# A change to a kernel

A Trainium2 kernel in Tile. Each change is traced through the code before it is run; then its result is given, and at the end why.

## The inputs

From the reference program:

~~~python
D_MODEL = 2048
BATCH = 1
SEQ = 256
DEPTH = 1
HEAD_DIM = 128
A_HEADS = 4
A_WIDTH = A_HEADS * HEAD_DIM
A_BLOCK = 256
A_TOPK = 3
A_QCHUNK = 32
RPE_BUCKETS = 32
RPE_MAX_DIST = 128
B_HEADS = 4
B_DK = 128
B_DV = 256
B_KWIDTH = B_HEADS * B_DK
B_VWIDTH = B_HEADS * B_DV
B_LOWRANK = 16
B_GATE_NORM = 16.0
B_CHUNK = 64
C_GROUPS = 4
C_GROUP_DIM = 128
C_WIDTH = C_GROUPS * C_GROUP_DIM
C_CHUNK = 128
N_BRANCH = 3
D_FF = 4 * D_MODEL
EPS = 1e-6
NEG_INF = -1e30
IN_WIDTHS = (A_WIDTH, A_WIDTH, A_WIDTH, B_KWIDTH, B_KWIDTH, B_VWIDTH, B_VWIDTH, B_LOWRANK, C_WIDTH, C_WIDTH, D_MODEL, D_MODEL, D_MODEL)
IN_WIDTH = sum(IN_WIDTHS)
kernel_name = "hybrid_moba_gla_gmlp_block"
_first_inputs = setup_inputs
_narrow_inputs = setup_inputs
~~~

The reference program's inputs, by name, type and shape:

~~~text
x: float32 [1, 256, 2048]
rpe_table: float32 [32, 4]
norm1_g: float32 [1, 2048]
w_in: float32 [1, 2048, 11792]
q_norm_g: float32 [1, 128]
k_norm_g: float32 [1, 128]
gla_lr_w: float32 [1, 16, 512]
gla_lr_b: float32 [1, 512]
gla_out_g: float32 [1, 256]
sg_ln_g: float32 [1, 512]
sg_ln_b: float32 [1, 512]
sg_w: float32 [1, 4, 128, 128]
sg_b: float32 [1, 4, 128]
w_br_a: float32 [1, 512, 2048]
w_br_b: float32 [1, 1024, 2048]
w_br_c: float32 [1, 512, 2048]
w_o: float32 [1, 2048, 2048]
norm2_g: float32 [1, 2048]
w_ff1: float32 [1, 2048, 8192]
w_ff2: float32 [1, 8192, 2048]
~~~

## The kernel

This version passes the check below.

~~~python
import math
from contextlib import ExitStack
import numpy as np
import concourse.bass as bass
import concourse.tile as tile
from concourse import mybir
from concourse._compat import with_exitstack
from concourse.masks import make_identity
F32 = mybir.dt.float32
F32R = mybir.dt.float32r
I32 = mybir.dt.int32
AF = mybir.ActivationFunctionType
ALU = mybir.AluOpType
AX = mybir.AxisListType
P = 128
T = 256
NT = 2
D = 2048
KT = D // P
HD = 128
NH = 4
DV = 256
CH = 64
LR = 16
FF = 4 * D
NB = 32
EPS = 1e-6
NEG = -1e30
GW = 512
KQ = 2
KL = 4
XC = 512
ORDERED = {mybir.EngineType.PE, mybir.EngineType.Activation, mybir.EngineType.DVE, mybir.EngineType.SP}
NT4 = 8
C_QA, C_KA, C_VA = 0, 512, 1024
C_QB, C_KB, C_VB, C_RB = 1536, 2048, 2560, 3584
C_LR = 4608
C_VC = 4624 + 512
C_GATE = 5648
PADS = (56, 24, 56)
ORDER = "P0 P1 P2 S3 P4 S5 S6 P7".split()
ORDER_O = "P0 P1 P6 P7 S2 P4 S3 P5".split()
ORDER_G = "P0 P1 S2 S3 P4 S5 S6 P7".split()
def seven_of(order):
    return [int(c[1]) for c in order if c[0] == "S"]
def rpe_onehot():
    n = np.arange(T - 1, -1, -1)
    exact = NB // 2
    nf = np.maximum(n, 1).astype(np.float32)
    large = exact + (np.log(nf / exact) / math.log(128 / exact) * (NB - exact)).astype(np.int32)
    b = np.where(n < exact, n, np.minimum(large, NB - 1))
    return (np.arange(NB)[:, None] == b[None, :]).astype(np.float32)
@with_exitstack
def trunk(ctx: ExitStack, tc: tile.TileContext, x, rpe_table, norm1_g, w_in, q_norm_g, k_norm_g,
          gla_lr_w, gla_lr_b, gla_out_g, sg_ln_g, sg_ln_b, sg_w, sg_b, w_br_a, w_br_b, w_br_c,
          w_o, norm2_g, w_ff1, w_ff2, onehot, out):
    nc = tc.nc
    mm = nc.tensor.matmul
    cpool = ctx.enter_context(tc.tile_pool(name="cpool", bufs=1))
    acts = ctx.enter_context(tc.tile_pool(name="acts", bufs=1))
    gpool = ctx.enter_context(tc.tile_pool(name="gpool", bufs=1))
    cpool.tile([P, PADS[0]], F32, name="pad0")
    gpool.tile([P, PADS[1]], F32, name="pad1")
    rpad = ctx.enter_context(tc.tile_pool(name="rpad", bufs=1, side="right"))
    rpad.tile([P, PADS[2]], F32, name="pad2")
    w_ctx = tc.tile_pool(name="wpool", bufs=3, side="right")
    wpool = w_ctx.__enter__()
    early_ctx = tc.tile_pool(name="early", bufs=1)
    early = early_ctx.__enter__()
    psum = ctx.enter_context(tc.tile_pool(name="psum", bufs=8, space=bass.MemoryType.PSUM))
    dpool = ctx.enter_context(tc.tile_pool(name="dpool", bufs=1, space=bass.MemoryType.DRAM))
    def bank(name):
        return psum.tile([P, 512], F32, tag="ps", name=name)
    V_N2, V_Q, V_K, V_SB = 0, KT, KT + 1, KT + 2
    NV = V_SB + NH
    rows1 = early.tile([KT, P], F32, name="rows1")
    h = cpool.tile([P, NT, D], F32, name="h")
    ident = cpool.tile([P, P], F32, name="ident")
    make_identity(nc, ident)
    rows2 = early.tile([NV, P], F32, name="rows2")
    nc.gpsimd.dma_start(rows2[V_N2:V_N2 + KT, :], norm2_g.rearrange("o (k p) -> (o k) p", p=P))
    nc.gpsimd.dma_start(rows2[V_Q:V_Q + 1, :], q_norm_g)
    nc.gpsimd.dma_start(rows2[V_K:V_K + 1, :], k_norm_g)
    nc.gpsimd.dma_start(rows2[V_SB:V_SB + NH, :], sg_b[0])
    rpe = early.tile([NB, NH], F32, name="rpe")
    nc.gpsimd.dma_start(rpe, rpe_table)
    oneh = early.tile([NB, T], F32, name="oneh")
    nc.gpsimd.dma_start(oneh, onehot)
    lrwb = early.tile([LR + 1, 512], F32, name="lrwb")
    nc.gpsimd.dma_start(lrwb[:LR, :], gla_lr_w[0])
    nc.gpsimd.dma_start(lrwb[LR:LR + 1, :], gla_lr_b)
    og = early.tile([P, DV], F32, name="og")
    nc.gpsimd.dma_start(og, gla_out_g.to_broadcast([P, DV]))
    lng = early.tile([P, 512], F32, name="lng")
    nc.gpsimd.dma_start(lng, sg_ln_g.to_broadcast([P, 512]))
    lnb = early.tile([P, 512], F32, name="lnb")
    nc.gpsimd.dma_start(lnb, sg_ln_b.to_broadcast([P, 512]))
    sgw = early.tile([P, NH, P], F32, name="sgw")
    nc.gpsimd.dma_start(sgw, sg_w[0].rearrange("g t s -> t g s"))
    def tri(name, op, pat, cm):
        t = early.tile([P, P], F32, name=name)
        nc.gpsimd.memset(t, 1.0)
        nc.gpsimd.affine_select(out=t, in_=t, compare_op=op, fill=0.0, base=0,
                                pattern=[[pat, P]], channel_multiplier=cm)
        return t
    upper = tri("upper", ALU.is_ge, 1, -1)
    cum = tri("cum", ALU.is_ge, 1, -1)
    nc.gpsimd.memset(cum[0:CH, CH:P], 0.0)
    rest = tri("rest", ALU.is_gt, -1, 1)
    nc.gpsimd.memset(rest[CH:P, 0:CH], 0.0)
    cum_r = early.tile([P, P], F32R, name="cum_r")
    nc.gpsimd.tensor_copy(cum_r, cum)
    rest_r = early.tile([P, P], F32R, name="rest_r")
    nc.gpsimd.tensor_copy(rest_r, rest)
    cind = early.tile([P, 2], F32, name="cind")
    nc.gpsimd.memset(cind, 0.0)
    nc.gpsimd.memset(cind[0:CH, 0:1], 1.0)
    nc.gpsimd.memset(cind[CH:P, 1:2], 1.0)
    def v3(t, a):
        return t.rearrange("p (a b) -> p a b", a=a)
    pending = []
    def later(fn=None):
        pending.append(fn)
    def step():
        if pending:
            fn = pending.pop(0)
            if fn is not None:
                fn()
    def drain():
        while pending:
            step()
    def rsqrt(dst, a, shape):
        s = early.tile(shape, F32, tag=f"rs_s{shape[1]}", name="rs_s", bufs=2)
        nc.scalar.activation(s, a, AF.Sqrt)
        nc.vector.reciprocal(dst, s)
        t = early.tile(shape, F32, tag=f"rs_t{shape[1]}", name="rs_t", bufs=2)
        nc.vector.tensor_mul(t, dst, dst)
        nc.vector.tensor_mul(t, t, a)
        nc.vector.tensor_scalar(t, t, -0.5, 1.5, op0=ALU.mult, op1=ALU.add)
        nc.vector.tensor_mul(dst, dst, t)
    def split_ps(dst, ps, scale=None):
        hi, lo = dst[..., 0:T], dst[..., T:2 * T]
        if scale is None:
            nc.scalar.activation(hi, ps, AF.Copy)
            nc.vector.tensor_tensor(lo, ps, hi.bitcast(F32), ALU.subtract)
        else:
            n = scale.shape[1]
            for j in range(n):
                nc.scalar.activation(hi[:, j, :], ps[:, j, :], AF.Copy, scale=scale[:, j:j + 1])
            for j in range(n):
                nc.vector.scalar_tensor_tensor(lo[:, j, :], ps[:, j, :], scale[:, j:j + 1], hi[:, j, :].bitcast(F32),
                                               op0=ALU.mult, op1=ALU.subtract)
    def fetch(src, r0, c0, w, parts=1, half=None):
        raw = wpool.tile([P, KL, GW], F32, tag="wraw", name="wraw", bufs=3)
        per = KL // parts
        for j in range(0, KL, per):
            rj = r0 + j * P
            if half is not None and 2 * j == KL:
                half()
            nc.sync.dma_start(raw[:, j:j + per, :w],
                              src[rj:rj + per * P, c0:c0 + w].rearrange("(k p) c -> p k c", p=P))
        return raw
    def split_w(raw, j0, w, parts=1):
        hi = wpool.tile([P, KQ, GW], F32R, tag="whi", name="whi", bufs=3)
        lo = wpool.tile([P, KQ, GW], F32R, tag="wlo", name="wlo", bufs=3)
        per = KQ // parts
        for j in range(0, KQ, per):
            src = raw[:, j0 + j:j0 + j + per, :w]
            nc.scalar.activation(hi[:, j:j + per, :w], src, AF.Copy)
            nc.vector.tensor_tensor(lo[:, j:j + per, :w], src, hi[:, j:j + per, :w].bitcast(F32), ALU.subtract)
        return hi, lo
    def weights(src, r0, nk, c0, w):
        for l in range(0, nk, KL):
            raw = fetch(src, r0 + l * P, c0, w)
            for j in range(0, KL, KQ):
                yield split_w(raw, j, w)
    def products(ps, act, k0, q, nk, hi, lo, w):
        for tt in range(NT):
            for j in range(KQ):
                k = q * KQ + j
                xh = act[:, k0 + k, tt * P:(tt + 1) * P]
                xl = act[:, k0 + k, T + tt * P:T + (tt + 1) * P]
                mm(ps[tt][:, :w], xh, hi[:, j, :w], start=(k == 0), stop=False)
                mm(ps[tt][:, :w], xh, lo[:, j, :w], start=False, stop=False)
                mm(ps[tt][:, :w], xl, hi[:, j, :w], start=False, stop=(k == nk - 1))
    def group_a(src, r0, nk, c0, w, act, k0=0):
        ps = [bank(f"ga{tt}") for tt in range(NT)]
        for q, (hi, lo) in enumerate(weights(src, r0, nk, c0, w)):
            products(ps, act, k0, q, nk, hi, lo, w)
            step()
        return ps
    def transpose4(ps, srcs):
        for i, s in enumerate(srcs):
            nc.tensor.transpose(ps[:, i * P:(i + 1) * P], s, ident)
    def columns(rows, n, name):
        ps = bank("cols")
        nc.tensor.transpose(ps[:, :n], rows, ident[:n, :n])
        t = cpool.tile([P, n], F32, name=name)
        nc.vector.tensor_copy(t, ps[:, :n])
        return t
    g1 = []
    xT = acts.tile([P, KT, 2 * T], F32R, tag="act0", name="xT")
    yT = acts.tile([P, KT, 2 * T], F32R, tag="act1", name="yT")
    def xt_pair(kp):
        ps = bank("xt")
        transpose4(ps, [h[:, tt, (2 * kp + j) * P:(2 * kp + j + 1) * P] for j in range(2) for tt in range(NT)])
        split_ps(xT[:, 2 * kp:2 * kp + 2, :], v3(ps, 2), g1[0][:, 2 * kp:2 * kp + 2])
    def load_x(c0, c1):
        nc.sync.dma_start(h[:, :, c0:c1], x[0, :, c0:c1].rearrange("(t p) c -> p t c", p=P))
    rb = early.tile([NB, NH, P], F32, name="rb")
    def first_group(c0):
        with tc.manual_schedule(engines=ORDERED):
            ps = [bank(f"ga{tt}") for tt in range(NT)]
            wts = {}
            warm = early.tile([P, 1], F32, name="warm")
            nc.vector.memset(warm, 1.0)
            nc.scalar.activation(warm, warm, AF.Sqrt)
            load_x(0, 256)
            nc.sync.dma_start(rows1, norm1_g.rearrange("o (k p) -> (o k) p", p=P))
            g1.append(columns(rows1, KT, "g1"))
            for q in range(KT // KQ + 1):
                if q < KT // KQ:
                    if q == 0:
                        raw = fetch(w_in[0], 0, c0, 512, parts=KL, half=lambda: load_x(256, 512))
                    elif q % 2 == 0:
                        load_x(q * 256, q * 256 + 512)
                        raw = fetch(w_in[0], q * KQ * P, c0, 512, parts=2)
                    xt_pair(q)
                    wts[q] = split_w(raw, q % 2 * KQ, 512, parts=KQ)
                    if q >= 4:
                        squares(q - 4)
                if q:
                    products(ps, xT, 0, q - 1, KT, *wts.pop(q - 1), 512)
            stats()
            cols = columns(rows2, NV, "cols")
            nc.vector.tensor_copy(rb, rpe.rearrange("b (h o) -> b h o", o=1).to_broadcast([NB, NH, P]))
        return ps, cols
    br_ctx = tc.tile_pool(name="br", bufs=1)
    br = br_ctx.__enter__()
    def t4(name):
        return br.tile([P, 1024], F32, tag="t4", name=name, bufs=NT4)
    def mask4(m):
        return m.bitcast(I32).rearrange("p (o t) -> p o t", o=1).to_broadcast([P, NH, P])
    r = gpool.tile([P, NT], F32, name="r")
    rq = early.tile([P, NT], F32, name="rq")
    rh = early.tile([P, NT], F32, name="rh")
    ssq = early.tile([P, NT, D // XC], F32, name="ssq")
    def squares(c):
        for tt in range(NT):
            junk = early.tile([P, XC], F32, tag="junk", name="junk")
            nc.scalar.activation(junk, h[:, tt, c * XC:(c + 1) * XC], AF.Square, accum_out=ssq[:, tt, c:c + 1])
    def stats():
        a = early.tile([P, NT], F32, name="st_a")
        nc.vector.tensor_reduce(out=a, in_=ssq, axis=AX.X, op=ALU.add)
        nc.vector.tensor_scalar(a, a, 1.0 / D, EPS, op0=ALU.mult, op1=ALU.add)
        rsqrt(r, a, [P, NT])
        nc.vector.tensor_scalar(rq, r, HD ** -0.5, None, op0=ALU.mult)
        nc.vector.tensor_mul(rh, r, r)
        nc.vector.tensor_scalar(rh, rh, 1.0 / HD, None, op0=ALU.mult)
    bias = [br.tile([P, NH, (tt + 1) * P], F32, name=f"bias{tt}") for tt in range(NT)]
    BW = 3 * P
    def bias_rows():
        bdram = dpool.tile([P, NH, BW], F32, name="bdram")
        for hp in range(2):
            ps = bank("pbias")
            for j in range(2):
                mm(ps[:, j * T:(j + 1) * T], rb[:, 2 * hp + j, :], oneh, start=True, stop=True)
            brow = v3(t4("brow")[:, :2 * BW], 2)
            nc.vector.memset(brow[:, :, T:], NEG)
            nc.vector.tensor_copy(brow[:, :, :T], v3(ps, 2))
            nc.gpsimd.dma_start(bdram[:, 2 * hp:2 * hp + 2, :], brow)
        for tt in range(NT):
            nc.gpsimd.dma_start(bias[tt], bass.AP(tensor=bdram.tensor, offset=bdram.offset + T - 1 - tt * P,
                                                  ap=[[NH * BW - 1, P], [BW, NH], [1, (tt + 1) * P]]))
    qk = {}
    def qk_norm(which, pqk, vg):
        sq, s8 = t4("sq"), early.tile([P, NT * NH], F32, tag="s8", name="s8", bufs=2)
        for tt in range(NT):
            nc.scalar.activation(sq[:, tt * 512:(tt + 1) * 512], pqk[tt], AF.Square)
        nc.vector.tensor_reduce(out=s8, in_=v3(sq, NT * NH), axis=AX.X, op=ALU.add)
        for tt in range(NT):
            sl = s8[:, tt * NH:(tt + 1) * NH]
            nc.vector.tensor_scalar(sl, sl, rh[:, tt:tt + 1], EPS, op0=ALU.mult, op1=ALU.add)
        r8 = early.tile([P, NT * NH], F32, tag="r8", name="r8", bufs=2)
        rsqrt(r8, s8, [P, NT * NH])
        qn = t4("qn")
        for tt in range(NT):
            sl = r8[:, tt * NH:(tt + 1) * NH]
            nc.vector.tensor_scalar(sl, sl, r[:, tt:tt + 1], None, op0=ALU.mult)
            nc.vector.tensor_tensor(v3(qn[:, tt * 512:(tt + 1) * 512], NH), v3(pqk[tt], NH),
                                    sl.rearrange("p (h o) -> p h o", o=1).to_broadcast([P, NH, HD]), ALU.mult)
        qk[which] = dst = v3(t4(which), NH)
        def turn(tt):
            ps = bank("qkt")
            transpose4(ps, [qn[:, (tt * NH + hh) * P:(tt * NH + hh + 1) * P] for hh in range(NH)])
            nc.scalar.activation(dst[:, :, tt * P:(tt + 1) * P], v3(ps, NH), AF.Copy, scale=cols[:, vg:vg + 1])
        later()
        later(lambda: turn(0))
        later(lambda: turn(1))
    sc, pT = {}, {}
    def scores(qi):
        n = (qi + 1) * P
        sc[qi] = s = br.tile([P, NH, n], F32, name=f"sc{qi}") if qi == 0 else v3(t4("sc1"), NH)
        per = 512 // n
        for b in range(NH // per):
            ps = bank("psc")
            for j in range(per):
                hh = b * per + j
                mm(ps[:, j * n:(j + 1) * n], qk["qT"][:, hh, qi * P:(qi + 1) * P], qk["kT"][:, hh, 0:n],
                   start=True, stop=True)
            nc.vector.scalar_tensor_tensor(s[:, b * per:(b + 1) * per, :], v3(ps, per), HD ** -0.5,
                                           bias[qi][:, b * per:(b + 1) * per, :], op0=ALU.mult, op1=ALU.add)
        nm = early.tile([P, NH], F32, tag="nm", name="nm", bufs=2)
        nc.vector.tensor_reduce(out=nm, in_=s, axis=AX.X, op=ALU.max, negate=True)
        sm = early.tile([P, NH], F32, tag="sm", name="sm", bufs=2)
        for hh in range(NH):
            nc.scalar.activation(s[:, hh, :], s[:, hh, :], AF.Exp, bias=nm[:, hh:hh + 1], accum_out=sm[:, hh:hh + 1])
        nc.vector.reciprocal(sm, sm)
        for hh in range(NH):
            nc.vector.tensor_scalar(s[:, hh, :], s[:, hh, :], sm[:, hh:hh + 1], None, op0=ALU.mult)
    def probs_t(qi, si):
        if si not in pT:
            pT[si] = v3(t4("pT0"), NH) if si == 0 else br.tile([P, NH, P], F32, name="pT1")
        ps = bank("ppt")
        transpose4(ps, [sc[qi][:, hh, si * P:(si + 1) * P] for hh in range(NH)])
        t0 = (qi - si) * P
        nc.scalar.activation(pT[si][:, :, t0:t0 + P], v3(ps, NH), AF.Copy)
    def attend(hp, va):
        ps = bank("pya")
        for j in range(2):
            hh = 2 * hp + j
            o = ps[:, j * T:(j + 1) * T]
            mm(o, va[:, 0, hh * P:(hh + 1) * P], pT[0][:, hh, :], start=True, stop=False, skip_group_check=True)
            mm(o[:, P:T], va[:, 1, hh * P:(hh + 1) * P], pT[1][:, hh, :], start=False, stop=True,
               skip_group_check=True)
        split_ps(yT[:, 2 * hp:2 * hp + 2, :], v3(ps, 2))
    pqa, cols = first_group(C_QA)
    qk_norm("qT", pqa, V_Q)
    pka = group_a(w_in[0], 0, KT, C_KA, 512, xT)
    qk_norm("kT", pka, V_K)
    later(bias_rows)
    pva = group_a(w_in[0], 0, KT, C_VA, 512, xT)
    va = v3(t4("va"), NT)
    for tt in range(NT):
        nc.scalar.activation(va[:, tt, :], pva[tt], AF.Copy, scale=r[:, tt:tt + 1])
    lrs = early.tile([P, NT, LR], F32, name="lrs")
    lrT = early.tile([LR + 1, T], F32, name="lrT")
    nc.vector.memset(lrT, 1.0)
    dec = early.tile([P, NT, NH, 2], F32, name="dec")
    G16 = 1.0 / 16.0
    dk = {}
    def lr_turn():
        ps = bank("lrt")
        for tt in range(NT):
            nc.tensor.transpose(ps[:LR, tt * P:(tt + 1) * P], lrs[:, tt, :], ident)
        nc.vector.tensor_copy(lrT[:LR, :], ps[:LR, :T])
    def log_sig():
        dk["la"] = la = v3(t4("la"), NT)
        pz = [bank("pz") for tt in range(NT)]
        sp = v3(t4("sp"), NT)
        for tt in range(NT):
            mm(pz[tt], lrT[:, tt * P:(tt + 1) * P], lrwb, start=True, stop=True)
        for tt in range(NT):
            nc.scalar.activation(sp[:, tt, :], pz[tt], AF.Abs)
        nc.scalar.activation(sp, sp, AF.Exp, scale=-1.0)
        nc.scalar.activation(sp, sp, AF.Ln, bias=1.0)
        for tt in range(NT):
            nc.vector.scalar_tensor_tensor(la[:, tt, :], pz[tt], 0.0, sp[:, tt, :], op0=ALU.min, op1=ALU.subtract)
        for e in ("lah", "lal"):
            dk[e] = br.tile([P, NT, 512], F32R, tag="t4r", name=e, bufs=2)
        nc.scalar.activation(dk["lah"], la, AF.Copy)
        nc.vector.tensor_tensor(dk["lal"], la, dk["lah"].bitcast(F32), ALU.subtract)
        for e in ("e1", "e2", "e3"):
            dk[e] = v3(t4(e), NT)
    def decays(tt):
        la = dk["la"][:, tt, :]
        pb, pr = bank("pb"), bank("pr")
        for ps, tri_r in ((pb, cum_r), (pr, rest_r)):
            mm(ps, tri_r, dk["lah"][:, tt, :], start=True, stop=False)
            mm(ps, tri_r, dk["lal"][:, tt, :], start=False, stop=True)
        pd = bank("pd")
        for hh in range(NH):
            mm(pd[:, 2 * hh:2 * hh + 2], la[:, hh * P:(hh + 1) * P], cind, start=True, stop=True)
        nc.scalar.activation(dk["e1"][:, tt, :], pb, AF.Exp, scale=G16)
        nc.scalar.activation(dk["e2"][:, tt, :], pb, AF.Exp, scale=-G16)
        nc.scalar.activation(dk["e3"][:, tt, :], pr, AF.Exp, scale=G16)
        nc.scalar.activation(dec[:, tt, :, :].rearrange("p h c -> p (h c)"), pd[:, :2 * NH], AF.Exp, scale=G16)
    wT = early.tile([P, NH, P], F32, name="wT")
    nc.gpsimd.memset(wT, 0.0)
    def w_turn():
        ps = bank("pwt")
        transpose4(ps, [sgw[:, g, :] for g in range(NH)])
        nc.vector.copy_predicated(wT, mask4(upper), v3(ps, NH))
    def mix(tt):
        ps = bank("pmx")
        for g in range(NH):
            mm(ps[:, g * P:(g + 1) * P], wT[:, g, :], v[:, tt, g * P:(g + 1) * P], start=True, stop=True)
        for g in range(NH):
            nc.vector.scalar_tensor_tensor(u[:, tt, g * P:(g + 1) * P], ps[:, g * P:(g + 1) * P],
                                           cols[:, V_SB + g:V_SB + g + 1], u[:, tt, g * P:(g + 1) * P],
                                           op0=ALU.add, op1=ALU.mult)
    def mix_turn(gp):
        ps = bank("pyc")
        transpose4(ps, [u[:, tt, (2 * gp + j) * P:(2 * gp + j + 1) * P] for j in range(2) for tt in range(NT)])
        k = 3 * NH + 2 * gp
        split_ps(yT[:, k:k + 2, :], v3(ps, 2))
    later(lambda: scores(0))
    later(lambda: scores(1))
    u, v = v3(t4("u"), NT), v3(t4("v"), NT)
    cuts = (0, 348, 694, 2 * 512 + LR)
    ends = (0, LR, LR + 512, 2 * 512 + LR)
    for c0, c1 in zip(cuts, cuts[1:]):
        pc = group_a(w_in[0], 0, KT, C_LR + c0, c1 - c0, xT)
        for i in range(3):
            a, b = max(c0, ends[i]), min(c1, ends[i + 1])
            if a >= b:
                continue
            for tt in range(NT):
                src = pc[tt][:, a - c0:b - c0]
                if i == 0:
                    nc.vector.tensor_scalar(lrs[:, tt, a:b], src, r[:, tt:tt + 1], None, op0=ALU.mult)
                else:
                    nc.scalar.activation((u, v)[i - 1][:, tt, a - ends[i]:b - ends[i]], src, AF.Gelu_apprx_tanh,
                                         scale=r[:, tt:tt + 1])
        if c0 == 0:
            later(lambda: probs_t(0, 0))
            later(lr_turn)
            later(lambda: probs_t(1, 0))
            later(lambda: probs_t(1, 1))
            later(log_sig)
            later(w_turn)
        elif c1 < cuts[-1]:
            later(lambda: attend(0, va))
            later(lambda: decays(0))
            later(lambda: attend(1, va))
            later(lambda: decays(1))
    mv = early.tile([P, NT, 2], F32, name="mv")
    for tt in range(NT):
        bs = early.tile([P, 6], F32, tag="bs", name="bs", bufs=2)
        nc.vector.bn_stats(bs, v[:, tt, :])
        nc.vector.bn_aggr(mv[:, tt, :], bs)
    va2 = early.tile([P, NT], F32, name="va2")
    nc.vector.tensor_scalar(va2, mv[:, :, 1], EPS, None, op0=ALU.add)
    vr = early.tile([P, NT], F32, name="vr")
    rsqrt(vr, va2, [P, NT])
    for tt in range(NT):
        vt = v[:, tt, :]
        nc.vector.tensor_scalar(vt, vt, mv[:, tt, 0:1], vr[:, tt:tt + 1], op0=ALU.subtract, op1=ALU.mult)
        nc.vector.tensor_mul(vt, vt, lng)
        nc.vector.tensor_add(vt, vt, lnb)
    for _ in range(3):
        later()
    for tt in range(NT):
        later(lambda tt=tt: mix(tt))
    later()
    for gp in range(2):
        later(lambda gp=gp: mix_turn(gp))
    pq = group_a(w_in[0], 0, KT, C_QB, 512, xT)
    qd, ki, ke = dk["e1"], dk["e2"], dk["e3"]
    for tt in range(NT):
        nc.vector.scalar_tensor_tensor(qd[:, tt, :], pq[tt], rq[:, tt:tt + 1], qd[:, tt, :], op0=ALU.mult, op1=ALU.mult)
    qdT, kiT = v3(t4("qdT"), NH), v3(t4("kiT"), NH)
    def qd_turn(src, dst, tt):
        ps = bank("qkt")
        transpose4(ps, [src[:, tt, hh * P:(hh + 1) * P] for hh in range(NH)])
        nc.scalar.activation(dst[:, :, tt * P:(tt + 1) * P], v3(ps, NH), AF.Copy)
    later(lambda: qd_turn(qd, qdT, 0))
    later(lambda: qd_turn(qd, qdT, 1))
    pk = group_a(w_in[0], 0, KT, C_KB, 512, xT)
    for tt in range(NT):
        nc.vector.scalar_tensor_tensor(ki[:, tt, :], pk[tt], r[:, tt:tt + 1], ki[:, tt, :], op0=ALU.mult, op1=ALU.mult)
        nc.vector.scalar_tensor_tensor(ke[:, tt, :], pk[tt], r[:, tt:tt + 1], ke[:, tt, :], op0=ALU.mult, op1=ALU.mult)
    later(lambda: qd_turn(ki, kiT, 0))
    later(lambda: qd_turn(ki, kiT, 1))
    amt = t4("am")
    nc.gpsimd.memset(amt, 0.0)
    def intra(tt):
        ps = bank("pam")
        for hh in range(NH):
            mm(ps[:, hh * P:(hh + 1) * P], kiT[:, hh, tt * P:(tt + 1) * P], qdT[:, hh, tt * P:(tt + 1) * P],
               start=True, stop=True)
        nc.vector.copy_predicated(v3(amt[:, tt * 512:(tt + 1) * 512], NH), mask4(cum), v3(ps, NH))
    later(lambda: intra(0))
    later(lambda: intra(1))
    am = amt.rearrange("p (n h t) -> p n h t", n=NT, h=NH)
    vb, ob, gate, st = {}, {}, {}, {}
    def states(hp, c):
        if c == 0:
            st[hp, 0] = v3(t4("st01"), 2)
            st[hp, 2] = br.tile([P, 512], F32, tag="st2", name="st2", bufs=2)
        dst = st[hp, 2] if c == 2 else st[hp, 0][:, c, :]
        tt, r0 = c // 2, (c % 2) * CH
        ps = bank("pst")
        for j in range(2):
            hh = 2 * hp + j
            mm(ps[:, j * DV:(j + 1) * DV], ke[r0:r0 + CH, tt, hh * P:(hh + 1) * P],
               vb[hp][r0:r0 + CH, tt, j * DV:(j + 1) * DV], start=True, stop=True)
        if c == 0:
            nc.vector.tensor_copy(dst, ps)
        else:
            for j in range(2):
                nc.vector.scalar_tensor_tensor(dst[:, j * DV:(j + 1) * DV], st[hp, 0][:, c - 1, j * DV:(j + 1) * DV],
                                               dec[:, tt, 2 * hp + j, c % 2:c % 2 + 1], ps[:, j * DV:(j + 1) * DV],
                                               op0=ALU.mult, op1=ALU.add)
    osq = early.tile([P, 2, NT, 2], F32, name="osq")
    def outputs(hp, tt):
        if tt == 0:
            ob[hp] = v3(t4("ob"), NT)
        ps = bank("po")
        for j in range(2):
            hh = 2 * hp + j
            o = ps[:, j * DV:(j + 1) * DV]
            mm(o, am[:, tt, hh, :], vb[hp][:, tt, j * DV:(j + 1) * DV], start=True, stop=False, skip_group_check=True)
            for cc in range(2):
                c = 2 * tt + cc
                if c:
                    s = st[hp, 2] if c == 3 else st[hp, 0][:, c - 1, :]
                    mm(o[cc * CH:(cc + 1) * CH, :], qdT[:, hh, c * CH:(c + 1) * CH], s[:, j * DV:(j + 1) * DV],
                       start=False, stop=True, skip_group_check=True)
        nc.scalar.activation(ob[hp][:, tt, :], ps, AF.Copy)
        for j in range(2):
            junk = early.tile([P, XC], F32, tag="junk", name="junk")
            nc.scalar.activation(junk[:, :DV], ob[hp][:, tt, j * DV:(j + 1) * DV], AF.Square,
                                 accum_out=osq[:, hp, tt, j:j + 1])
    def out_norm(hp):
        o4 = osq[:, hp].rearrange("p t j -> p (t j)")
        nc.vector.tensor_scalar(o4, o4, 1.0 / DV, EPS, op0=ALU.mult, op1=ALU.add)
        r4 = early.tile([P, 2 * NT], F32, tag="r4", name="r4", bufs=2)
        rsqrt(r4, o4, [P, 2 * NT])
        for tt in range(NT):
            for j in range(2):
                o = ob[hp][:, tt, j * DV:(j + 1) * DV]
                nc.vector.scalar_tensor_tensor(o, o, r4[:, 2 * tt + j:2 * tt + j + 1],
                                               gate[hp][:, tt, j * DV:(j + 1) * DV], op0=ALU.mult, op1=ALU.mult)
    def out_turn(hp, i):
        ps = bank("ybt")
        transpose4(ps, [ob[hp][:, tt, (2 * i + j) * P:(2 * i + j + 1) * P] for j in range(2) for tt in range(NT)])
        k = NH + 4 * hp + 2 * i
        split_ps(yT[:, k:k + 2, :], v3(ps, 2))
    for hp in range(2):
        pvb = group_a(w_in[0], 0, KT, C_VB + hp * 512, 512, xT)
        vb[hp] = v3(t4("vb"), NT)
        for tt in range(NT):
            nc.scalar.activation(vb[hp][:, tt, :], pvb[tt], AF.Copy, scale=r[:, tt:tt + 1])
        for c in range(3):
            later(lambda hp=hp, c=c: states(hp, c))
        later()
        for tt in range(NT):
            later(lambda hp=hp, tt=tt: outputs(hp, tt))
        prb = group_a(w_in[0], 0, KT, C_RB + hp * 512, 512, xT)
        gate[hp] = v3(t4("gate"), NT)
        for tt in range(NT):
            gv = gate[hp][:, tt, :]
            nc.scalar.activation(gv, prb[tt], AF.Sigmoid, scale=r[:, tt:tt + 1])
            nc.vector.scalar_tensor_tensor(gv, prb[tt], r[:, tt:tt + 1], gv, op0=ALU.mult, op1=ALU.mult)
            for j in range(2):
                nc.vector.tensor_mul(gv[:, j * DV:(j + 1) * DV], gv[:, j * DV:(j + 1) * DV], og)
        later(lambda hp=hp: out_norm(hp))
        later()
        for i in range(2):
            later(lambda hp=hp, i=i: out_turn(hp, i))
    pg = [group_a(w_in[0], 0, KT, C_GATE, 512, xT)]
    drain()
    br_ctx.__exit__(None, None, None)
    early_ctx.__exit__(None, None, None)
    ffp = ctx.enter_context(tc.tile_pool(name="ffp", bufs=1, reuse_waits="tile"))
    hsq = gpool.tile([P, NT, 4], F32, name="hsq")
    r2 = gpool.tile([P, NT], F32, name="r2")
    hs = gpool.tile([P, NT], F32, name="hs")
    def kinds_of(pairs, tag, bufs, per):
        out = {}
        for i in range(0, len(pairs), per):
            t = ffp.tile([P, per, 2, 4, P], F32R, tag=tag, name="kinds", bufs=bufs)
            out.update({kp: t[:, j] for j, kp in enumerate(pairs[i:i + per])})
        return out
    def block_sums(a, s):
        b = a.rearrange("p j (t c) -> p (j t) c", c=P)
        nc.vector.tensor_sub(b[:, 3], b[:, 1], b[:, 3])
        nc.vector.tensor_sub(b[:, 1], b[:, 0], b[:, 1])
        nc.vector.tensor_sub(b[:, 0], b[:, 3], b[:, 0])
        nc.vector.tensor_add(b[:, 2], b[:, 2], b[:, 0])
        def split():
            nc.scalar.activation(s[:, 0], b, AF.Copy)
            nc.vector.tensor_tensor(s[:, 1], b, s[:, 0].bitcast(F32), ALU.subtract)
        return split
    def both(fns):
        def go():
            rest = [r for r in [f() for f in fns] if r]
            return both(rest) if rest else None
        return go if fns else None
    def turn_into(dst, ks, srcs, gain=None, kinds={}, fn=AF.Copy):
        banks, halves, rest = [], [], []
        for s in srcs:
            banks.append(bank("tt"))
            transpose4(banks[-1], s)
        for k, ps in zip(ks, banks):
            a = ffp.tile([P, 2, T], F32, tag="half", name="half", bufs=3)
            halves.append(a)
            if gain is None:
                nc.scalar.activation(a, v3(ps, 2), fn)
            else:
                for j in range(2):
                    nc.scalar.activation(a[:, j, :], v3(ps, 2)[:, j, :], fn, scale=gain[:, k + j:k + j + 1])
        for k, a in zip(ks, halves):
            if dst is not None:
                split_ps(dst[:, k:k + 2, :], a)
            if k // 2 in kinds:
                rest.append(lambda a=a, s=kinds[k // 2]: block_sums(a, s))
        return both(rest)
    W2 = 2 * GW
    class Group:
        def __init__(self, src, r0, c0, act, sums, order, first, last, k0=0):
            self.src, self.r0, self.c0, self.act, self.sums, self.order = src, r0, c0, act, sums, order
            self.k0 = k0
            self.first, self.last = first, last
            self.banks, self.done = {}, {}
            z = sum(c[0] == "S" for c in order)
            p = len(order) - z
            self.total = dict(c11=6 * p + 3 * z, c12=6 * p + 3 * z, c21=6 * p + 3 * z, c22=6 * p,
                              P1=3 * z, P5=3 * z, P6=3 * z, P7=3 * z)
        def three(self, role, ah, al, wh, wl):
            if role not in self.banks:
                self.banks[role], self.done[role] = bank(role), 0
            for a, w in ((ah, wh), (ah, wl), (al, wh)):
                n = self.done[role]
                mm(self.banks[role], a, w, start=(n == 0), stop=(n == self.total[role] - 1))
                self.done[role] = n + 1
    def block(g, kp, tt, j):
        k, a = g.k0 + 2 * kp + j, made[g.act] if isinstance(g.act, str) else g.act
        return a[:, k, tt * P:(tt + 1) * P], a[:, k, T + tt * P:T + (tt + 1) * P]
    def kind(g, kp, i):
        return g.sums[kp][:, 0, i, :], g.sums[kp][:, 1, i, :]
    def fetch2(g, kp):
        raw = ffp.tile([P, 2, W2], F32, tag="fraw", name="fraw", bufs=3)
        nc.sync.dma_start(raw, g.src[g.r0 + 2 * kp * P:g.r0 + (2 * kp + 2) * P, g.c0:g.c0 + W2]
                          .rearrange("(k p) c -> p k c", p=P))
        return raw.rearrange("p k (c w) -> p (k c) w", c=2)
    slot = [0]
    def parts():
        i = slot[0] = (slot[0] + 1) % 3
        return (hlp.tile([P, 4, GW], F32R, tag=f"fhi{i}", name="fhi"),
                hlp.tile([P, 4, GW], F32R, tag=f"flo{i}", name="flo"))
    def split2(hi, lo, a, b, src, step=4):
        for i in range(a, b, step):
            e = min(b, i + step)
            nc.scalar.activation(hi[:, i:e], src[:, i - a:e - a], AF.Copy)
            nc.vector.tensor_tensor(lo[:, i:e], src[:, i - a:e - a], hi[:, i:e].bitcast(F32), ALU.subtract)
    def weight_sums(q, raws):
        raw = raws[q]
        ts = ffp.tile([P, 4, GW], F32, tag="fsum", name="fsum")
        raws[q] = raw, ts
        nc.vector.tensor_tensor(ts[:, 0:2], raw[:, 1:3], raw[:, 0:1].to_broadcast([P, 2, GW]), ALU.add)
        nc.vector.tensor_add(ts[:, 2], ts[:, 0], raw[:, 2])
        nc.vector.tensor_add(ts[:, 3], ts[:, 2], raw[:, 3])
    def prep(piece, raws):
        g, what, kp, q = piece
        raw = raws[q]
        hi, lo = parts()
        if what == "P":
            split2(hi, lo, 0, 4, raw, 2 if q == 0 else 4)
        elif what == "A":
            split2(hi, lo, 0, 3, raw[0][:, 1:4])
        else:
            raw, ts = raws.pop(q)
            split2(hi, lo, 0, 4, ts, 2)
        return hi, lo
    def multiply(piece, w, half=None):
        g, what, kp, q = piece
        hi, lo = w
        if what == "P":
            for tt in range(NT):
                for j in range(2):
                    for c in range(2):
                        g.three(f"c{tt + 1}{2 - c}", *block(g, kp, tt, j), hi[:, 2 * j + c], lo[:, 2 * j + c])
                if tt == 0 and half is not None:
                    half()
        else:
            if what == "A":
                todo = (("P1", block(g, kp, 0, 0)), ("c12", kind(g, kp, 2)), ("c11", block(g, kp, 0, 1)))
            else:
                todo = (("P5", kind(g, kp, 3)), ("P7", kind(g, kp, 1)), ("P6", kind(g, kp, 0)),
                        ("c21", block(g, kp, 1, 1)))
            for i, (role, a) in enumerate(todo):
                g.three(role, *a, hi[:, i], lo[:, i])
    def new_u():
        return ffp.tile([P, 4, GW], F32, tag="fu", name="fu", bufs=3)
    def seven(g):
        b = g.banks
        u = new_u()
        nc.scalar.activation(u[:, 1], b["P1"], AF.Copy)
        nc.vector.tensor_add(u[:, 0], u[:, 1], b["P6"])
        nc.vector.tensor_add(u[:, 3], u[:, 0], b["P7"])
        nc.vector.tensor_sub(u[:, 0], b["P5"], u[:, 0])
        nc.vector.tensor_sub(u[:, 2], b["P5"], u[:, 3])
        return u
    def turns(dst, n, c, src, gain, kinds, fn):
        return turn_into(dst, [n * 8 + c * 4 + 2 * jp for jp in range(2)],
                  [[src(tt, (c * 4 + 2 * jp + j) * P) for j in range(2) for tt in range(NT)] for jp in range(2)],
                  gain, kinds, fn)
    def residual(n):
        def into(tt, c, src):
            hv = h[:, tt, n * W2 + c * GW:n * W2 + (c + 1) * GW]
            nc.vector.tensor_add(hv, src, hv)
        def first(g):
            u = seven(g)
            for tt, c in ((0, 1), (1, 1), (0, 0), (1, 0)):
                into(tt, c, u[:, 2 * tt + c])
        def squares_of(c):
            for tt in range(NT):
                u = ffp.tile([P, 2, T], F32, tag="half", name="half", bufs=3).rearrange("p j t -> p (j t)")
                hv = h[:, tt, n * W2 + c * GW:n * W2 + (c + 1) * GW]
                nc.scalar.activation(u, hv, AF.Square, accum_out=hsq[:, tt, 2 * n + c:2 * n + c + 1])
        def last(g):
            for c in (1, 0):
                for tt in range(NT):
                    into(tt, c, g.banks[f"c{tt + 1}{2 - c}"])
            def src(tt, c0):
                return h[:, tt, n * W2 + c0:n * W2 + c0 + P]
            def norm():
                squares_of(1)
                squares_of(0)
                if n:
                    nc.vector.tensor_reduce(out=hs, in_=hsq, axis=AX.X, op=ALU.add)
                    nc.vector.tensor_scalar(hs, hs, 1.0 / D, EPS, op0=ALU.mult, op1=ALU.add)
                    return root
                return None
            def root():
                nc.scalar.activation(r2, hs, AF.Sqrt)
                nc.vector.reciprocal(r2, r2)
                t = gpool.tile([P, NT], F32, name="rt")
                nc.vector.tensor_mul(t, r2, r2)
                nc.vector.tensor_mul(t, t, hs)
                nc.vector.tensor_scalar(t, t, -0.5, 1.5, op0=ALU.mult, op1=ALU.add)
                nc.vector.tensor_mul(r2, r2, t)
            return [None, lambda: turns(made["hT"], n, 1, src, n2c, hS, AF.Copy),
                    lambda: turns(made["hT"], n, 0, src, n2c, hS, AF.Copy), norm]
        return first, last
    def square_in(ph, n):
        def first(g):
            g.u = seven(g)
        def last(g):
            b, u = g.banks, g.u
            if not fS:
                fS.update(kinds_of(seven_of(ORDER), "xs", 1, 4))
                made["fT"] = acts.tile([P, KT, 2 * T], F32R, tag="act1", name="fT")
            for i, name in ((1, "c11"), (3, "c21"), (0, "c12"), (2, "c22")):
                nc.vector.tensor_add(u[:, i], u[:, i], b[name])
            def relu(c):
                for tt in range(NT):
                    nc.scalar.activation(u[:, 2 * tt + c], u[:, 2 * tt + c], AF.Relu,
                                         scale=r2[:, tt:tt + 1])
            def src(tt, c0):
                return u[:, 2 * tt + c0 // GW, c0 % GW:c0 % GW + P]
            return [lambda: (relu(1), relu(0)) and None, lambda: turns(made["fT"], n, 1, src, None, fS, AF.Square),
                    lambda: turns(made["fT"], n, 0, src, None, fS, AF.Square)]
        return first, last
    def add_in(ph, n):
        ends = ph == FF // D - 1
        def into(tt, c, src):
            hv = h[:, tt, n * W2 + c * GW:n * W2 + (c + 1) * GW]
            nc.vector.tensor_add(hv, src, hv)
            return hv
        def first(g):
            g.u = u = seven(g)
            if ends:
                for tt, c in ((0, 1), (1, 1), (0, 0), (1, 0)):
                    into(tt, c, u[:, 2 * tt + c])
        def last(g):
            for tt in range(NT):
                for c in range(2):
                    hv = into(tt, c, g.banks[f"c{tt + 1}{2 - c}"])
                    if ends:
                        c0 = n * W2 + c * GW
                        nc.sync.dma_start(out[0, tt * P:(tt + 1) * P, c0:c0 + GW], hv)
            if not ends:
                nc.gpsimd.dma_start(h[:, :, n * W2:(n + 1) * W2], g.u.rearrange("p (t c) w -> p t (c w)", t=NT),
                                    accum_op=ALU.add)
            return []
        return first, last
    def gate_in(i, hf):
        def first(g):
            g.u = seven(g)
        def last(g):
            b, u = g.banks, g.u
            gates[i, hf] = u
            for j, name in ((1, "c11"), (3, "c21"), (0, "c12"), (2, "c22")):
                nc.vector.tensor_add(u[:, j], u[:, j], b[name])
            def sigmoid():
                for tt in range(NT):
                    v = u[:, 2 * tt:2 * tt + 2]
                    nc.scalar.activation(v, v, AF.Sigmoid, scale=r[:, tt:tt + 1])
            if (i, hf) == (2, 1):
                mS.update(kinds_of(seven_of(ORDER_O), "xs", 1, 4))
                return [sigmoid, lambda: merged_turn(0, 1, gates[0, 0])]
            return [sigmoid]
        return first, last
    def merged_turn(n, c, m):
        def src(tt, c0):
            return m[:, 2 * tt + c0 // GW, c0 % GW:c0 % GW + P]
        return turns(mT, n, c, src, None, mS, AF.Copy)
    def branch_in(i, hf):
        def last(g):
            u = gates[i, hf]
            for tt in range(NT):
                for c in (1, 0):
                    v = u[:, 2 * tt + c]
                    nc.vector.tensor_mul(v, g.banks[f"c{tt + 1}{2 - c}"], v)
            if i:
                m = gates[0, hf]
                nc.vector.tensor_add(m, m, u)
            if (i, hf) == (2, 1):
                hS.update(kinds_of(seven_of(ORDER), "fu", 3, 2))
                made["hT"] = acts.tile([P, KT, 2 * T], F32R, tag="act0", name="hT")
                return [None, lambda: merged_turn(1, 1, m), lambda: merged_turn(1, 0, m)]
            if (i, hf) == (1, 1):
                return [None, lambda: merged_turn(0, 0, gates[0, 0])]
            return []
        return lambda g: None, last
    gates, mS, hS, fS = {}, {}, {}, {}
    n2c = cols[:, V_N2:V_N2 + KT]
    mT = yT
    made = {}
    xS = kinds_of(seven_of(ORDER_G), "xs", 1, 4)
    groups = []
    for hf in range(2):
        for i, (wsrc, k0, nk) in enumerate(((w_br_a, 0, 4), (w_br_b, 4, 8), (w_br_c, 12, 4))):
            if (i, hf) != (0, 0):
                groups.append(Group(w_in[0], 0, C_GATE + i * D + hf * W2, xT, xS, ORDER_G, *gate_in(i, hf)))
            groups.append(Group(wsrc[0], 0, hf * W2, yT, {}, [f"P{j}" for j in range(nk // 2)], *branch_in(i, hf), k0))
    for n in range(2):
        groups.append(Group(w_o[0], 0, n * W2, mT, mS, ORDER_O, *residual(n)))
    for ph in range(FF // D):
        for n in range(2):
            groups.append(Group(w_ff1[0], 0, ph * D + n * W2, "hT", hS, ORDER, *square_in(ph, n)))
        for n in range(2):
            groups.append(Group(w_ff2[0], ph * D, n * W2, "fT", fS, ORDER, *add_in(ph, n)))
    pieces, quads = [], []
    for g in groups:
        for c in g.order:
            kp = int(c[1])
            pieces += [(g, w, kp, len(quads)) for w in ("P" if c[0] == "P" else "AB")]
            quads.append((g, kp))
    raws, wts, after = {}, {}, []
    LEAD = 2
    def ready(i):
        if i < len(pieces):
            q = pieces[i][3]
            while len(fetched) < min(q + 3, len(quads)):
                raws[len(fetched)] = fetch2(*quads[len(fetched)])
                fetched.append(1)
            wts[i] = prep(pieces[i], raws)
            if i + 1 < len(pieces) and pieces[i + 1][1] == "A":
                weight_sums(pieces[i + 1][3], raws)
    def xs_turn(kp):
        srcs = [h[:, tt, (2 * kp + j) * P:(2 * kp + j + 1) * P] for j in range(2) for tt in range(NT)]
        return turn_into(None, [2 * kp], [srcs], g1[0], xS)
    todo = {}
    def run(i, when):
        for fn in todo.pop((i, when), ()):
            rest = fn and fn()
            if rest:
                todo.setdefault((i + 1, "early"), []).insert(0, rest)
    fetched = []
    with tc.manual_schedule(engines=ORDERED):
        u = gates[0, 0] = new_u()
        def first_sigmoid(c):
            for tt in range(NT):
                nc.scalar.activation(u[:, 2 * tt + c], pg[c][tt], AF.Sigmoid, scale=r[:, tt:tt + 1])
        first_sigmoid(0)
        ps = [bank(f"ga{tt}") for tt in range(NT)]
        pg.append(ps)
        src, ahead, rest = weights(w_in[0], 0, KT, C_GATE + 512, 512), [], []
        ahead.append(next(src))
        ahead.append(next(src))
        pairs = seven_of(ORDER_G)
        for q in range(KT // KQ):
            if q + 2 < KT // KQ:
                ahead.append(next(src))
            rest = [r for r in [f() for f in rest] if r]
            products(ps, xT, 0, q, KT, *ahead.pop(0), 512)
            if pairs:
                rest.append(xs_turn(pairs.pop(0)))
        w_ctx.__exit__(None, None, None)
        hlp = ctx.enter_context(tc.tile_pool(name="hlp", bufs=1, side="right", reuse_waits="tile"))
        for i in range(LEAD):
            ready(i)
        first_sigmoid(1)
        for i, piece in enumerate(pieces):
            g = piece[0]
            ends = i + 1 == len(pieces) or pieces[i + 1][0] is not g
            if ends:
                g.first(g)
            ready(i + LEAD)
            run(i, "early")
            multiply(piece, wts.pop(i), half=lambda: run(i, "half"))
            run(i, "half")
            run(i, "late")
            if ends:
                for (d, when), fn in zip(((1, "early"), (1, "late"), (2, "half"), (3, "early")), g.last(g)):
                    todo.setdefault((i + d, when), []).append(fn)
_INS = ['x', 'rpe_table', 'norm1_g', 'w_in', 'q_norm_g', 'k_norm_g', 'gla_lr_w', 'gla_lr_b', 'gla_out_g',
        'sg_ln_g', 'sg_ln_b', 'sg_w', 'sg_b', 'w_br_a', 'w_br_b', 'w_br_c', 'w_o', 'norm2_g', 'w_ff1', 'w_ff2']
def kernel(**inputs):
    import concourse.bacc as _bacc
    from concourse.bass_utils import run_bass_kernel_spmd as _run
    nc = _bacc.Bacc("TRN2", target_bir_lowering=False, num_devices=1)
    arrays, args = {}, []
    for name in _INS + ['onehot']:
        a = rpe_onehot() if name == 'onehot' else np.ascontiguousarray(inputs[name])
        arrays[f"in_{name}_dram"] = a
        args.append(nc.dram_tensor(f"in_{name}_dram", a.shape, mybir.dt.from_np(a.dtype), kind="ExternalInput").ap())
    args.append(nc.dram_tensor("out_0_dram", (1, T, D), F32, kind="ExternalOutput").ap())
    with tile.TileContext(nc) as tc:
        trunk(tc, *args)
    r = _run(nc, [arrays], core_ids=[0])
    return r.results[0]["out_0_dram"]
~~~

## The check

Each version is built for the chip and then run in the instruction-level simulator with its race detector on. The run must end, and the outputs must be finite and agree with the reference within bounds. A version can fail by a data race, a semaphore race, a deadlock, NaN or inf, wrong values, a read of memory that it has not written, or a refusal by the build. The simulator fills memory that was never written with NaN and refuses most reads of bytes that still belong to an earlier tile. Tile gives a tile its slot at its first write; tiles of one tag take their slots in the order in which the code first writes them, while other ready work may be reordered; a deadlock over slots is found when the kernel is built. The race detector takes semaphore waits and drains, with what follows from them, as order. Queue order serves between TensorE's matmuls and transposes, except in the row-tile case below; on another engine it does not order a compute instruction's write after an earlier compute instruction's read, whatever the distance. It also counts as data races, when nothing orders them, two engines on one PSUM bank and 32-partition quadrant, reads included; two matmuls from different row tiles of one tiling mode into one bank and quadrant; and two Pool instructions in which different Q7 cores both read or both write the same 16 partitions, the cores being counted from each operand's start partition. A wait on an engine's compute instruction covers its earlier compute instructions. Most reads of SBUF or PSUM bytes last written under another tensor's name are refused, padding included.

## Change 1, to the kernel above

~~~diff
--- before.py
+++ after.py
@@ -39,6 +39,7 @@
 C_GATE = 5648
 PADS = (56, 24, 56)
 ORDER = "P0 P1 P2 S3 P4 S5 S6 P7".split()
+ORDER_F2 = "P0 P1 S2 S3 P4 S5 S6 P7".split()
 ORDER_O = "P0 P1 P6 P7 S2 P4 S3 P5".split()
 ORDER_G = "P0 P1 S2 S3 P4 S5 S6 P7".split()
 def seven_of(order):
@@ -741,7 +742,7 @@
         def last(g):
             b, u = g.banks, g.u
             if not fS:
-                fS.update(kinds_of(seven_of(ORDER), "xs", 1, 4))
+                fS.update(kinds_of(seven_of(ORDER_F2), "xs", 1, 4))
                 made["fT"] = acts.tile([P, KT, 2 * T], F32R, tag="act1", name="fT")
             for i, name in ((1, "c11"), (3, "c21"), (0, "c12"), (2, "c22")):
                 nc.vector.tensor_add(u[:, i], u[:, i], b[name])
@@ -755,7 +756,8 @@
                     lambda: turns(made["fT"], n, 0, src, None, fS, AF.Square)]
         return first, last
     def add_in(ph, n):
-        ends = ph == FF // D - 1
+        out_now = ph == FF // D - 1
+        ends = out_now and n == 1
         def into(tt, c, src):
             hv = h[:, tt, n * W2 + c * GW:n * W2 + (c + 1) * GW]
             nc.vector.tensor_add(hv, src, hv)
@@ -775,6 +777,9 @@
             if not ends:
                 nc.gpsimd.dma_start(h[:, :, n * W2:(n + 1) * W2], g.u.rearrange("p (t c) w -> p t (c w)", t=NT),
                                     accum_op=ALU.add)
+                if out_now:
+                    nc.gpsimd.dma_start(out[0, :, n * W2:(n + 1) * W2].rearrange("(t p) c -> p t c", p=P),
+                                        h[:, :, n * W2:(n + 1) * W2])
             return []
         return first, last
     def gate_in(i, hf):
@@ -833,7 +838,7 @@
         for n in range(2):
             groups.append(Group(w_ff1[0], 0, ph * D + n * W2, "hT", hS, ORDER, *square_in(ph, n)))
         for n in range(2):
-            groups.append(Group(w_ff2[0], ph * D, n * W2, "fT", fS, ORDER, *add_in(ph, n)))
+            groups.append(Group(w_ff2[0], ph * D, n * W2, "fT", fS, ORDER_F2, *add_in(ph, n)))
     pieces, quads = [], []
     for g in groups:
         for c in g.order:
~~~

### Trace

1. The hunks, in order.
   - New constant `ORDER_F2`, with seven-product pairs 2, 3, 5, 6. `ORDER` has 3, 5, 6.
   - `square_in` fills `fS` from `ORDER_F2` (tag `xs`, bufs 1, per 4).
   - `add_in` splits `ends` into `out_now` and `n == 1`. Phase 3, n=0 now goes through the accumulating DMA from `g.u` (tag `fu`).
   - A gpsimd DMA is added from `h[:, :, 0:1024]` to `out`.
   - The w_ff2 groups use `ORDER_F2`.

2. Space for `fS`. `kinds_of` loops over `range(0, len(pairs), 4)` and allocates `[P, per, 2, 4, P]` with per=4. Three or four pairs both give one tile of 4·2·4·128·4 = 16384 bytes per partition. `xs` does not grow.

3. Matmul counts with z=4, p=4.
   - c11, c12 and c21 total 24+12=36: four P pieces give 6 each, and four S pairs give 3 each.
   - c22 totals 24, from the P pieces alone. P1, P5, P6 and P7 total 12 each.
   - `start` and `stop` land on the first and last product of each bank. The roles use eight banks, and the P roles open at the third quad.

4. Who writes the new pair `fS[2]`? `turns(n, c)` uses k = 8n+4c+2jp, so kp = k//2. For n=0, c=1 this gives kp 2 and 3, and for n=0, c=0 it gives kp 0 and 1. For n=1 it gives kp 6, 7 and then 4, 5. Pair 2 is therefore written during the second w_ff1 group, a whole group before w_ff2 reads it. The data exists in code order.

5. Does `half` (bufs=3) still suffice? `turn_into` writes both `half` tiles of a call in its first loop. A tile whose pair is in `kinds` stays alive past the call: `block_sums` updates it, and only the returned `split` reads it last. `run` moves each returned function to `(i + 1, "early")`.

6. Trip by hand: phase 0, square_in n=0, whose last piece has index L. `zip` sets relu at (L+1, early), `turns(c=1)` at (L+1, late) and `turns(c=0)` at (L+2, half).
   - L+1 late: a1 (kp 2) and a2 (kp 3) are written. With `fS` = {2, 3, 5, 6}, both enter `rest`.
   - L+2 early: `block_sums` runs for both in place. The splits are queued for (L+3, early), so a1 and a2 stay alive.
   - L+2 half: the piece is P1, so `half()` runs after tt=0. `turns(c=0)` writes a3 (kp 0) by an ACT activation, then must write a4 (kp 1) before the second loop reads a3 in `split_ps`.
   - L+3 early: the splits of a1 and a2 are issued only here.

7. Live tiles at the first write of a4: a1, a2 and a3, which is all three slots. The release of a1 or a2 needs `nc.scalar.activation(s[:, 0], b, AF.Copy)` and the DVE subtract at L+3. The release of a3 needs `split_ps` after the second loop has started. All of these ACT instructions come after the a4 write in code order. The block is `tc.manual_schedule(engines=ORDERED)` and ORDERED contains Activation, so the scheduler may not move a split ahead. The write of a4 waits for a slot that only later ACT work frees, which is a cycle.

8. Is that count also met in the old code? With {3, 5, 6}, a1 (kp 2) is freed by `split_ps` within its own call and only a2 is held. Then a3 and a4 fit in two free slots. For n=1 only kp 6 is held from the first call, again leaving two. `hS` uses {3, 5, 6} with the same result. `mS` holds both 2 and 3 in `merged_turn(0, 1)`, but that call runs at the first piece of branch (2,1). Its splits fall at the first piece of the following group, early, and `merged_turn(1, 1)` comes at that piece's late point. `xs_turn` allocates a single `half` per call. So the double hold followed by another pair one piece later is new.

9. The `add_in` change. `g.u` for phase 3, n=0 holds its `fu` slot until the accumulate DMA, as in phases 0 to 2, and the next `new_u` comes in a later `first`. `hS` takes two of the three `fu` slots and leaves one, which is enough. The accumulate reads and writes `h` after the four DVE adds. The DMA to `out` reads `h` afterwards. The Trainium skill says that DMAs on one queue are not ordered and need the completion semaphore; Tile tracks this RAW on `h` and emits the wait. Both sides are `[128, 2, 1024]` fp32, with no cast. The n=1 stores cover columns 1024 to 2047, disjoint from the new store.

10. Weighing. The output path closes on the tracked dependency through `h`. The `half` cycle does not depend on timing: four tiles must coexist in three slots under a fixed ACT order. It is met in phase 0, during the second w_ff1 group, while slots are assigned at the build. The forecast is a deadlock over slots.

Verdict before the run: it deadlocks (chance of passing: 4 in 100).

### Result

The version deadlocked.

~~~text
DeadlockException: Deadlock detected!
Tile half_5924 (needed by I-5925, InstActivation from kernel.py::601) is waiting for a slot of tag 'half' (without tag= or offset=, a tile's tag is its name) of pool 'ffp' (bufs=3); all of that tag's slots are held by half_5878, half_5880, half_5922.
Tile fraw_5996 (needed by I-5997, InstDMACopy from kernel.py::636) is waiting for a slot of tag 'fraw' (without tag= or offset=, a tile's tag is its name) of pool 'ffp' (bufs=3); all of that tag's slots are held by fraw_5826, fraw_5886, fraw_5976.
If the tiles on a line above must be live at the same time, raise bufs= for their tag or give some of them another tag.
  line 918, in kernel: with tile.TileContext(nc) as tc:
~~~

## Trying a fix

Steps 6 and 7 found it: half_5924 is a4; half_5878, half_5880 and half_5922 are a1, a2 and a3. The fraw wait likely follows from the stuck order. Seven-product pairs 2 and 3 share one `turns` call; taking pair 1 instead of 2 holds one tile and keeps four.

~~~diff
--- before.py
+++ after.py
@@ -40,5 +40,5 @@
 PADS = (56, 24, 56)
 ORDER = "P0 P1 P2 S3 P4 S5 S6 P7".split()
-ORDER_F2 = "P0 P1 S2 S3 P4 S5 S6 P7".split()
+ORDER_F2 = "P0 P2 S1 S3 P4 S5 S6 P7".split()
 ORDER_O = "P0 P1 P6 P7 S2 P4 S3 P5".split()
 ORDER_G = "P0 P1 S2 S3 P4 S5 S6 P7".split()
~~~

Pairs 1, 3, 5 and 6 put one seven-product pair in each `turns` call. At L+2 a2, a3 and a4 fill three slots, and a1 is already free. A fourth buffer would need 2048 more bytes; this patch adds none. The order keeps its P P S S P S S P shape, so counts and banks stay. The remaining risk is a hidden fault in the accumulate and store to `out`, whose order rests on tracked accesses to `h`. Chance of passing: 88 in 100.

The patched version passed the check.

The run confirms that the new order removes the slot deadlock, and that no further fault shows in the check; it was not run on a chip. The patch cures the fault, adding no wait or buffer, and keeps four seven-product pairs for w_ff2, giving up only the choice of pair 2. The `add_in` hunk passed only together with the rest, so no run proves it alone.

## Why change 1 failed

A tag may not need more live tiles than its bufs when the releases stand later in a fixed order. The rule comes from the slot message and from `manual_schedule(engines=ORDERED)`. Before the change `ORDER` summed only pair 3 of pairs 2 and 3, so `split_ps` freed pair 2's tile within its own call and the next call found two slots.

On a chip. The build stops while the instructions are being ordered, so no program exists and nothing reaches a chip.

The trace in hindsight. The forecast was right. Steps 5 to 7 decided it. One detail is wrong: they number the loops of `turn_into` without its transpose loop, so the writes of `half` stand in the second loop and `split_ps` in the third; the order of writes and reads, and the count of four, hold. Step 8 holds too: `ORDER_O` also sums pairs 2 and 3 together, but the next call comes after their splits. The trace did not foresee the second waiting tag, `fraw`. The patched version keeps the `add_in` change, so the check accepts step 9's accumulate into `h` followed by the store to `out`.

To carry over. When an order string or set changes which tiles get deferred work, recount the live tiles of that tag at each later allocation up to the deferred read, against its bufs. Do so per call, because two deferred tiles in one call may exceed what the same number spread over two calls does not.
